# A change to a kernel

A Trainium2 kernel in Tile. Each change is traced through the code before it is run; then its result is given, and at the end why.

## The inputs

From the reference program:

~~~python
D_MODEL = 1024
BATCH = 1
SEQ = 2048
DEPTH = 1
DEC_BATCH = 1
DEC_SEQ = 64
PAST_LEN = 1024
CHUNK = 64
MIX_WIDTH = D_MODEL
HG_WIDTH = MIX_WIDTH // 2
RG_WIDTH = MIX_WIDTH - HG_WIDTH
HG_HEAD_DIM = 128
HG_HEADS = HG_WIDTH // HG_HEAD_DIM
RG_BLOCKS = 8
RG_BLOCK_DIM = RG_WIDTH // RG_BLOCKS
CONV_WIDTH = 4
RG_C = 8.0
D_FF = 4 * D_MODEL
N_MOD = 6
EPS = 1e-6
IN_WIDTH = 4 * HG_WIDTH + 2 * RG_WIDTH
kernel_name = "hymba_hgrn2_rglru_streaming_step"
_drawn_inputs = setup_inputs
def setup_inputs(seed: int = 0) -> dict:
    key = jax.random.key(seed)
    ks = jax.random.split(key, 32)
    nrm = lambda k, shape, s: jax.random.normal(k, shape, jnp.float32) * s
    a_c = jax.random.uniform(ks[0], (DEPTH, RG_WIDTH), jnp.float32, 0.9, 0.999)
    a0 = a_c ** (1.0 / RG_C)
    rg_lambda = jnp.log(a0) - jnp.log1p(-a0)
    return {
        "x_prompt": nrm(ks[1], (BATCH, SEQ, D_MODEL), 1.0),
        "x_sample": nrm(ks[2], (DEC_BATCH, DEC_SEQ, D_MODEL), 1.0),
        "c_prompt": nrm(ks[3], (BATCH, D_MODEL), 1.0),
        "c_sample": nrm(ks[4], (DEC_BATCH, D_MODEL), 1.0),
        "state_hgrn": nrm(ks[5], (DEPTH, DEC_BATCH, HG_HEADS, HG_HEAD_DIM, HG_HEAD_DIM), 0.3),
        "state_rglru": nrm(ks[6], (DEPTH, DEC_BATCH, RG_WIDTH), 0.5),
        "cache_conv": nrm(ks[7], (DEPTH, DEC_BATCH, CONV_WIDTH - 1, RG_WIDTH), 1.0),
        "hg_lb_logits": nrm(ks[8], (DEPTH + 1, HG_WIDTH), 0.5),
        "w_ada": nrm(ks[9], (DEPTH, D_MODEL, N_MOD * D_MODEL), D_MODEL ** -0.5),
        "b_ada": nrm(ks[10], (DEPTH, N_MOD * D_MODEL), 0.02),
        "w_in": nrm(ks[11], (DEPTH, D_MODEL, IN_WIDTH), D_MODEL ** -0.5),
        "hg_norm_gain": 1.0 + nrm(ks[12], (DEPTH, HG_WIDTH), 0.02),
        "conv_w": nrm(ks[13], (DEPTH, CONV_WIDTH, RG_WIDTH), CONV_WIDTH ** -0.5),
        "conv_b": nrm(ks[14], (DEPTH, RG_WIDTH), 0.02),
        "rg_wa": nrm(ks[15], (DEPTH, RG_BLOCKS, RG_BLOCK_DIM, RG_BLOCK_DIM), RG_BLOCK_DIM ** -0.5),
        "rg_ba": nrm(ks[16], (DEPTH, RG_WIDTH), 0.02),
        "rg_wx": nrm(ks[17], (DEPTH, RG_BLOCKS, RG_BLOCK_DIM, RG_BLOCK_DIM), RG_BLOCK_DIM ** -0.5),
        "rg_bx": nrm(ks[18], (DEPTH, RG_WIDTH), 0.02),
        "rg_lambda": rg_lambda,
        "w_out": nrm(ks[19], (DEPTH, MIX_WIDTH, D_MODEL), MIX_WIDTH ** -0.5),
        "w_up": nrm(ks[20], (DEPTH, D_MODEL, D_FF), D_MODEL ** -0.5),
        "w_down": nrm(ks[21], (DEPTH, D_FF, D_MODEL), D_FF ** -0.5),
        "final_gain": 1.0 + nrm(ks[22], (D_MODEL,), 0.02),
    }
def setup_inputs(seed=0):
    import zlib
    import numpy as np
    out = dict(_drawn_inputs(seed))
    spreads = {}
    factors = {'state_hgrn': 6.96,
     'hg_norm_gain': 25.142,
     'rg_ba': 8.0,
     'rg_bx': 8.0,
     'final_gain': 7.604,
     'cache_conv': 3.128}
    for name, (base, spread) in spreads.items():
        noise = np.random.default_rng([zlib.crc32(name.encode()), seed]).standard_normal(out[name].shape)
        drawn = base * np.exp(spread * noise) if base else spread * noise
        out[name] = __import__('jax').numpy.asarray(drawn.astype(out[name].dtype))
    for name, factor in factors.items():
        out[name] = (out[name] * factor).astype(out[name].dtype)
    return out
~~~

## The kernel

This version passes the check below. Parts that the changes do not touch are left out, as marked.

~~~python
from contextlib import ExitStack, contextmanager
import numpy as np
import concourse.bass as bass
import concourse.tile as tile
from concourse import mybir
from concourse._compat import with_exitstack
F32 = mybir.dt.float32
F32R = mybir.dt.float32r
I32 = mybir.dt.int32
U8 = mybir.dt.uint8
AF = mybir.ActivationFunctionType
ALU = mybir.AluOpType
AX = mybir.AxisListType
PSUM = bass.MemoryType.PSUM
DRAM = bass.MemoryType.DRAM
P = 128
D = 1024
KD = 8
DFF = 4096
NH = 4
BLK = 512
LS = 64
EPS = 1e-6
ADA = [20.5, 21.1, 18.0]
AFIN = [25.5, 26.1, 20.0]
PARTS = [0, 1, 2, 4, 3, 5]
SH1, SC1, G1, SC2, SH2, G2 = range(6)
CFG = dict(hd=2, w=6, raw=3, gr='G', f0='GGGGG', blk=32, proj='GG', proj0='GV', vo0='GG', vo='VV', up='VV', down='VV')
KX = ["u0", "w0", "w1", "u1", "w2", "w3", "u2", "u3", "w4", "u4", "w5", "u5", "u6", "u7"]
KA = [17.5, 21.7, 26.5, 31, 35.3, 39.6, 43.9, 48.2]
KW = [19.6, 22, 24.3, 26.6, 33.5, 38]
KID = [1, 0, 4, 2, 5, 6, 7, 3]
RANK = dict(p0=10, p1=12, iv=11.9, og=20, rgi=18, rgs=21.55, p2=20, p3=22, gr=24, o3=11.1, o0=7, o1=7.1, o2=11.2, os=7.4, c0=5, c1=4.0, c2=7, c3=8, cs=9, O=64)
RANKL = dict(p0=5.7, p1=8.0, iv=11.9, og=20, rgi=18, rgs=21.55, p2=21.05, p3=22, gr=24, o3=11.1, o0=7, o1=7.1, o2=8.28, os=6.3, c0=9, c1=8.0, c2=7, c3=8, cs=9, O=64)
RANK0 = dict(p0=6, p1=6.1, iv=11.9, og=16, rgi=18, rgs=21.05, p2=20, p3=26.0, gr=24, o3=14.4, o0=7, o1=7.1, o2=7.2, os=7.4, c0=7.0, c1=6, c2=12.46, c3=7.45, cs=9, O=60)
GELU_C = 1.0 / 0.044715
GELU_K = 2.0 * 0.7978845608028654 * 0.044715
def consts():
    ident = np.eye(P, dtype=np.float32)
    masks = np.zeros((P, 7, 64), np.float32)
    s = np.arange(P)[:, None]
    j = np.arange(64)[None, :]
    for l in range(7):
        hs = 1 << l
        masks[:, l] = s // hs == 2 * (j // hs)
    return ident, masks
IN_UNIT = list(range(24))
# ... lines 48 to 73 left out
    def cols(w, n):
        return w.reshape(KD, P, -1, n).transpose(2, 1, 0, 3)
# ... lines 76 to 105 left out
def hymba_step(ctx: ExitStack, tc: tile.TileContext, i: dict, o: dict):
    nc = tc.nc
    V, S, G, T, Q = nc.vector, nc.scalar, nc.gpsimd, nc.tensor, nc.sync
    SEQ = i["x_prompt"].shape[1]
    NB = SEQ // BLK
# ... lines 111 to 113 left out
    w_up, w_down = i["w_up"], i["w_down"]
    EG = dict(G=G, V=V)[CFG["gr"]]
    EP = [dict(G=G, V=V)[x] for x in CFG["proj"]]
    EP0 = [dict(G=G, V=V)[x] for x in CFG["proj0"]]
    EU = [dict(G=G, V=V)[x] for x in CFG["up"]]
    EV = [dict(G=G, V=V)[x] for x in CFG["vo"]]
    EV0 = [dict(G=G, V=V)[x] for x in CFG["vo0"]]
    ED = [dict(G=G, V=V)[x] for x in CFG["down"]]
    def pool(name, bufs, **k):
        return ctx.enter_context(tc.tile_pool(name=name, bufs=bufs, **k))
# ... lines 124 to 128 left out
    vop = pool("vop", 7)
    hdp = pool("hdp", CFG["hd"])
    xap = pool("xap", 2)
    rowp = pool("rowp", 2)
# ... lines 133 to 138 left out
    x2d = dr.tile([SEQ + LS, D], F32, name="x2d")
    gscr = dr.tile([4, D], F32, name="gscr")
    with tc.high_priority(offset=tc.cur_priority + 1000):
        cols = cst.tile([P, P], F32, name="cols")
        Q.dma_start(cols, i["small"])
        ident = cst.tile([P, P], F32, name="ident")
        Q.dma_start(ident, i["ident"])
        ones = cst.tile([P, 1], F32, name="ones")
        G.memset(ones, 1.0)
        silc = cst.tile([P, 2, KD], F32, name="silc")
        sg = cst.tile([P, 2 * KD], F32, name="silc_sg")
# ... lines 150 to 153 left out
    masks = cst.tile([P, 7, 64], U8, name="masks")
    lbt = cst.tile([P, 6, 4], F32, name="lbt")
    lb, omlb, momlb = lbt[:, 0], lbt[:, 1], lbt[:, 2]
    spt = cst.tile([P, 6, 4], F32, name="spt")
# ... lines 158 to 172 left out
        V.tensor_tensor(z, lam, w, op=ALU.min)
        S.activation(z, z, AF.Exp)
        V.tensor_scalar_max(sp8, w, 0.0)
        V.tensor_scalar(w, z, 2.0, None, op0=ALU.add)
# ... lines 177 to 185 left out
        V.tensor_scalar(sp8, sp8, 8.0, None, op0=ALU.mult)
        V.tensor_scalar(msp8, sp8, -1.0, None, op0=ALU.mult)
    def load_small():
        mraw = xap.tile([P, 7, 64], F32, tag="xa", name="mraw")
        Q.dma_start(mraw, i["masks"])
        G.tensor_copy(masks, mraw)
    Sst = cst.tile([P, NH, P], F32, name="Sst")
    carry = cst.tile([P, 4, 3], F32, name="carry")
    hcol = cst.tile([P, 4], F32, name="hcol")
    hcol_s = cst.tile([P, 4], F32, name="hcol_s")
    carry_s = cst.tile([P, 4, 3], F32, name="carry_s")
    modc = cst.tile([P, 6, 2, KD], F32, name="modc")
    def split_raw(raw, eng):
        wt = wp.tile([P, 2, 1024], F32R, tag="w", name="wt")
        S.copy(wt[:, 0], raw)
        eng.tensor_tensor(wt[:, 1], raw, wt[:, 0].bitcast(F32), op=ALU.subtract)
        return wt
    def load_raw(src, pool_=None, tag="raw", after=None):
        raw = (pool_ or rawp).tile([P, 1024], F32, tag=tag, name="raw")
        d = Q.dma_start(raw, src)
        if after is not None:
            gate(d, after)
        return raw
    kept = {}
    def keep(key):
        kept[key] = dr.tile([P, 2, 1024], F32, name="kept_" + "".join(map(str, key)))
        return kept[key]
    def load_kept(key):
        wt = wp.tile([P, 2, 1024], F32R, tag="w", name="wt")
        G.dma_start(wt, kept[key])
        return wt
    def unit(wmat, u, nco, eng, key=None, b=0):
        if key is not None and b:
            wt = load_kept((key, u))
        else:
            wt = split_raw(load_raw(wmat[u]), eng)
            if key is not None:
                (G if eng is G else Q).dma_start(keep((key, u)), wt.bitcast(F32))
        return wt.rearrange("p a (k c) -> p a k c", c=nco)
    acc0 = []
    HL = ((0, 0), (0, 1), (1, 0))
    def ada_sum(acc, raw, which, k0, n):
        for k in range(n):
            ck = silc[:, which, k0 + k:k0 + k + 1]
            if k0 + k < 2:
                V.tensor_scalar(acc[:, k % 2], raw[:, k], ck, None, op0=ALU.mult)
            else:
                V.scalar_tensor_tensor(acc[:, k % 2], raw[:, k], ck, acc[:, k % 2], op0=ALU.mult, op1=ALU.add)
    def ada_raw(src, own=False):
        raw = xap.tile([P, D], F32, tag="xa", name="raw") if own else rowp.tile([P, 1028], F32, tag="row", name="raw")[:, :1024]
        d = Q.dma_start(raw, src)
        if acc0:
            gate(d, acc0[0])
        return raw
    def ada_fin(acc, which, j):
        V.tensor_add(acc[:, 0], acc[:, 0], acc[:, 1])
        ps = pax.tile([P, 512], F32, tag="ax", name="ps_ada")
        for m in range(2):
            mm = T.matmul(ps[:, m:m + 1], lhsT=acc[:, 0, m * P:(m + 1) * P], rhs=ones, start=True, stop=True)
        V.tensor_add(modc[:, 0:2, which, j], ps[:, 0:2], cols[:, 16 + j:32 + j:8])
        return mm
    def ada_first(which):
        accs = adp.tile([P, 2, 2, 2 * P], F32, tag="ada", name="ada_acc")
        for j in range(KD):
            acc = accs[:, j % 2]
            for k0 in (0, 4):
                raw = ada_raw(w_ada1[j][:, k0:k0 + 4].rearrange("p k c -> p (k c)"))
                ada_sum(acc, raw.rearrange("p (k c) -> p k c", k=4), which, k0, 4)
                if k0 == 0 and j:
                    ada_fin(accs[:, 1 - j % 2], which, j - 1)
                yield
        ada_fin(acc, which, KD - 1)
    def ada_part(part, which, after=None, own=False):
        acc = (rowp if after else adp).tile([P, D], F32, tag="row" if after else "ada", name="ada_acc")
        for k in range(KD):
            src = w_ada2[part - 2, k]
            if after:
                raw = load_raw(src, *((vop, "vo") if k % 2 else (adp, "ada")), after[0])
            else:
                raw = ada_raw(src, own)
            ck = silc[:, which, k:k + 1]
            if k == 0:
                V.tensor_scalar(acc, raw, ck, None, op0=ALU.mult)
            else:
                V.scalar_tensor_tensor(acc, raw, ck, acc, op0=ALU.mult, op1=ALU.add)
            yield
        ps = pax.tile([P, 512], F32, tag="ax", name="ps_ada")
        for k in range(KD):
            T.matmul(ps[:, k:k + 1], lhsT=acc[:, k * P:(k + 1) * P], rhs=ones, start=True, stop=True)
        mc = modc[:, part, which]
        V.tensor_add(mc, ps[:, 0:KD], cols[:, 16 + part * 8:24 + part * 8])
        if part in (G1, G2):
            ps = pax.tile([P, 512], F32, tag="ax", name="ps_row")
            T.transpose(ps[:KD, :P], mc, ident)
            gr = smp.tile([KD, P], F32, tag="grow", name="grow", bufs=1)
            V.tensor_copy(gr, ps[:KD, :P])
            r = (part == G2) * 2 + which
            Q.dma_start(gscr[r].rearrange("(k p) -> k p", p=P), gr)
    def row_load(src, n=P, after=None):
        t = rowp.tile([P, 1028], F32, tag="row", name="row")
        t = t[:, :D]
        d = Q.dma_start(t[:n], src.partition_broadcast(n))
        if after is not None:
            gate(d, after)
        return t
    def rsqrt(ms, n, nn):
        y = smp.tile([P, 8], F32, tag="rsq", name="rsq")
        t = smp.tile([P, 8], F32, tag="rst", name="rst")
        p = smp.tile([P, 8], F32, tag="rsp", name="rsp")
# ... lines 295 to 306 left out
        V.scalar_tensor_tensor(y, p, 1.0, y, op0=ALU.add, op1=ALU.mult)
        return y
    def rms_rstd(x, junk, n):
        ss = smp.tile([P, 8], F32, tag="ss", name="ss")
        S.activation(junk[:n], x[:n], AF.Square, accum_out=ss[:n, 0:1])
        V.tensor_scalar(ss[:n, 0:1], ss[:n, 0:1], 1.0 / D, EPS, op0=ALU.mult, op1=ALU.add)
        return rsqrt(ss, n, 1)
    def norm_T(xn, hn, XT, t0, n, which, psc, psh):
        hv = hn.rearrange("p (k t) -> p k t", t=P)
        for hf in range(2):
            ps = pax.tile([P, 512], F32, tag="ax", name="ps_T")
# ... lines 318 to 328 left out
            S.copy(XT.p[0][:, ks, t0:t0 + n], hv[:, ks, :n])
            V.tensor_tensor(XT.p[1][:, ks, t0:t0 + n], hv[:, ks, :n], XT.p[0][:, ks, t0:t0 + n].bitcast(F32), op=ALU.subtract)
            if which:
                XT.pair(ks)
    class Split:
        def __init__(self, pool, tag, k, name):
            t = pool.tile([P, k, 1216], F32R, tag=tag, name=name)
            self.p, self.s = (t[:, :, 0:576], t[:, :, 640:1216]), t[:, :, 512:640]
        def op(self, q, k, a, e):
            return self.p[q][:, k, a:e]
        def both(self, k):
            return self.s[:, k]
        def pair(self, ks):
            G.tensor_copy(self.s[:, ks, LS:], self.p[1][:, ks, BLK:BLK + LS].bitcast(F32))
    def mg_tile(shape, dt, name):
        return mgp.tile(shape, dt, tag="mg", name=name)
    class Side:
        def __init__(self, name):
            self.t = [mg_tile([P, 1152], F32R, name) for _ in range(4)]
        def hi(self, k, a, e):
            return self.t[k][:, a:e]
        def lows(self, k, a, e):
            if a < BLK:
                yield 0, self.t[k][:, 640 + a:640 + min(e, BLK)]
            if e > BLK:
                a0 = max(a, BLK)
                yield a0 - a, self.t[k][:, LS + a0:LS + e]
        def op(self, q, k, a, e):
            return self.t[k][:, 640 * q + a:640 * q + e]
        def both(self, k):
            return self.t[k][:, BLK:BLK + 2 * LS]
# ... lines 360 to 362 left out
    for b in range(NB):
        B = Block()
        B.b, B.last = b, b == NB - 1
        B.ready, B.late = {}, None
        B.T = BLK + (LS if B.last else 0)
        B.pieces = [(0, 288), (288, 288)] if B.last else [(0, 512)]
        B.toks = [(t * P, P, 0, xp, b * BLK + t * P) for t in range(4)]
        if B.last:
            B.toks = B.toks + [(BLK, LS, 1, xs, 0)]
        B.order = [4, 0, 1, 2, 3] if B.last else [0, 1, 2, 3]
        B.segs = [(0, BLK, 0)] + ([(BLK, LS, 1)] if B.last else [])
        blocks.append(B)
    def rows(tok):
        return P if tok[2] else tok[1]
    def passes(tok, x, k):
        t0, n, which = tok[:3]
        if which:
            return [(x.both(k), 0), (x.both(k), 1)]
        return [(x.op(q, k, t0, t0 + n), a) for a, q in HL]
    def halves(dst, ps, n, which):
        if not which:
            return ps[:n]
        S.copy(dst, ps[n:2 * n])
        V.tensor_tensor(dst, dst, ps[:n], op=ALU.add)
        return dst
    def cuts(B):
        for p0, pn in B.pieces:
            for s0, sn, which in B.segs:
                a, e = max(p0, s0), min(p0 + pn, s0 + sn)
                if a < e:
                    yield (p0, pn), which, a, e
    def gate(dma, ins):
        tc.add_manual_dep(dma.ins, ins.ins.name,
                          mybir.DependencyInfo(mybir.DependencyClass.Sync, mybir.DependencyReason.DATA),
                          reason="late load")
    def x_load(src, n, after, row=False):
        x = rowp.tile([P, 1028], F32, tag="row", name="x_a")[:, :D] if row else xap.tile([P, D], F32, tag="xa", name="x_a")
        d = Q.dma_start(x[:n], src)
        if after is not None:
            gate(d, after)
        return x
    def phase_A1(B, after=None):
        ss = smp.tile([P, 8], F32, tag="ss", name="ss_a")
        for t in range(4):
            x = x_load(xp[B.toks[t][4]:B.toks[t][4] + P], P, after)
            S.activation(x, x, AF.Square, accum_out=ss[:, t:t + 1])
        V.tensor_scalar(ss[:, 0:4], ss[:, 0:4], 1.0 / D, EPS, op0=ALU.mult, op1=ALU.add)
        B.rs = rsqrt(ss, P, 4)
    def phase_A(B, after=None):
        B.XT = Split(xtp, "xt", KD, "XT1")
        if B.last:
            n = LS
            x = x_load(xs, n, after)
            hd = hdp.tile([P, 2560], F32, tag="hd", name="hd_a")
            rs = rms_rstd(x, hd[:, :D], n)
            V.tensor_scalar(x[:n], x[:n], rs[:n, 0:1], None, op0=ALU.mult)
            norm_T(x, hd[:, 0:D], B.XT, BLK, n, 1, SC1, SH1)
        hd = hdp.tile([P, 2560], F32, tag="hd", name="hd_a")
        ps = pax.tile([P, 512], F32, tag="ax", name="ps_rs")
        for t in range(4):
            T.matmul(ps[:, t * P:(t + 1) * P], lhsT=B.rs[:, t:t + 1].to_broadcast([P, P]), rhs=ident, start=True, stop=True)
        rb = hd[:, 0:BLK]
        S.copy(rb, ps)
        for k2 in range(4):
            x = x_load(i["x_t"][B.b, k2], P, after, k2 > 1).rearrange("p (k t) -> p k t", k=2)
            for kk in range(2):
                k = 2 * k2 + kk
                sc, sh = modc[:, SC1, 0, k:k + 1], modc[:, SH1, 0, k:k + 1]
                hi, lo = (y[:, k, :BLK] for y in B.XT.p)
                V.scalar_tensor_tensor(x[:, kk], x[:, kk], sc, rb, op0=ALU.mult, op1=ALU.mult)
                S.activation(hi, x[:, kk], AF.Identity, bias=sh)
                V.scalar_tensor_tensor(lo, x[:, kk], sh, hi.bitcast(F32), op0=ALU.add, op1=ALU.subtract)
    def phase_A0(B):
        raw = [mg_tile([P, 2, BLK], F32, "xT0") for _ in range(4)]
        B.XT = Split(xtp, "xt", KD, "XT1")
        ring = [[hdp.tile([P, 2560], F32, tag="hd", name="ada_h")[:, :2048].rearrange("p (k c) -> p k c", k=KD)]
                for _ in range(2)] + [[mg_tile([P, 4, 2 * P], F32, "ada_w") for _ in range(2)] for _ in range(2)]
        def ada_load(j):
            r = ring[j % 4]
            n = KD // len(r)
            for q, t in enumerate(r):
                Q.dma_start(t, w_ada1[j][:, q * n:q * n + n])
        xs0 = [vop.tile([P, D], F32, tag="vo", name="x_a0") for _ in range(4)]
        ss = smp.tile([P, 8], F32, tag="ss", name="ss_a0")
        def stats(t):
            r0 = B.toks[t][4]
            Q.dma_start(xs0[t], xp[r0:r0 + P])
            junk = xap.tile([P, D], F32, tag="xa", name="junk")
            S.activation(junk, xs0[t], AF.Square, accum_out=ss[:, t:t + 1])
        def tok(t, rs):
# ... lines 453 to 457 left out
            for hf in range(2):
                ps = pax.tile([P, 512], F32, tag="ax", name="ps_T0")
# ... lines 460 to 462 left out
                for q in range(2):
                    S.copy(raw[hf * 2 + q][:, :, t * P:(t + 1) * P],
                           ps[:, q * 256:q * 256 + 256].rearrange("p (q t) -> p q t", t=P))
        ws, ps = {}, {}
        units = [0, 4, 1, 5, 16, 17]
        def get(n):
            c = units[n]
            ws[c] = unit(w_in, IN_UNIT[c], P, G, "in")
            ps[c] = [pmu, pmu, pmu, pmd, pmd, pax][n].tile([P, 512], F32, tag=["mu", "mu", "mu", "md", "md", "ax"][n], name="ps_in")
# ... lines 472 to 478 left out
        def ada_at(j):
            with sec(-1, KX.index(f"u{j}") / 10 + 5):
                ada_load(j)
        for j in range(4):
            ada_at(j)
        accs = adp.tile([P, 2, 2, 2 * P], F32, tag="ada", name="ada_acc")
        def chain(j):
            with sec(-1, 10 + j):
                acc = accs[:, j % 2]
                r = ring[j % 4]
                for q, t in enumerate(r):
                    ada_sum(acc, t, 0, q * (KD // len(r)), KD // len(r))
                if j < KD - 4:
                    ada_at(j + 4)
            return acc
        def modulate(j, acc):
            with sec(-1, 10 + j):
                fin = ada_fin(acc, 0, j)
                h, sc, sh = raw[j // 2][:, j % 2], modc[:, SC1, 0, j:j + 1], modc[:, SH1, 0, j:j + 1]
                S.activation(B.XT.p[0][:, j, :BLK], h, AF.Identity, scale=sc, bias=sh)
                S.activation(h, h, AF.Identity, scale=sc, bias=sh)
                B.late = V.tensor_tensor(B.XT.p[1][:, j, :BLK], h, B.XT.p[0][:, j, :BLK].bitcast(F32), op=ALU.subtract)
            return fin
        for n in range(6):
# ... lines 503 to 505 left out
        for j, n in first_order():
            with tc.issue_after(mm.ins):
# ... lines 508 to 511 left out
                with sec(-1, 10 + j):
                    for q, (a, x) in enumerate(HL):
                        mm = T.matmul(ps[c], lhsT=ws[c][:, a, j], rhs=B.XT.p[x][:, j, :BLK],
                                      start=(j == 0 and q == 0), stop=(j == KD - 1 and q == 2))
        B.ready = {c: [p] for c, p in ps.items()}
    def proj(B, c0):
# ... lines 518 to 521 left out
        for p0, pn in B.pieces:
            ps = pmu.tile([P, 512], F32, tag="mu", name="ps_in")
            for k in range(KD):
                for q, (a, x) in enumerate(HL):
                    T.matmul(ps[:, :pn], lhsT=w[:, a, k], rhs=B.XT.p[x][:, k, p0:p0 + pn],
                             start=(k == 0 and q == 0), stop=(k == KD - 1 and q == 2))
            out.append(ps)
        return out
    def pcuts(B, pss):
        for ((p0, pn), which, a, e), in zip(cuts(B)):
            ps = pss[[x[0] for x in B.pieces].index(p0)]
            s0 = B.segs[which][0]
            yield ps[:, a - p0:e - p0], which, a - s0, e - s0
    def rg_tmp(B):
        if B.b == 0:
            return wp.tile([P, 2048], F32, tag="w", name="rgtmp")
        return rowp.tile([P, 1028], F32, tag="row", name="rgtmp")
    def rg_in(B):
        B.rg = []
        for s0, n, which in B.segs:
            r = Block()
            r.n = n
            if which == 0:
                r.X = [xap.tile([P, 2, BLK], F32, tag="xa", name="rgX") for _ in range(2)]
# ... lines 546 to 550 left out
            else:
                t = adp.tile([P, D], F32, tag="ada", name="rg_s")
# ... lines 553 to 556 left out
                r.carry, r.hcol, r.first = carry_s, hcol_s, False
            B.rg.append(r)
        for c in range(4):
            pss = proj(B, 4 * BLK + c * P)
# ... lines 561 to 568 left out
            for which, r in enumerate(B.rg):
                n = r.n
                if which:
                    G.tensor_copy(r.pad[:, 0:3], cols[:, 108 + c:120:4])
                elif r.first:
                    G.memset(r.pad[:, 0:3], 0.0)
                else:
# ... lines 576 to 581 left out
                for m, dst in enumerate((r.R[c], r.X[c])):
                    ps = pax.tile([P, 512], F32, tag="ax", name="ps_rg")
                    T.matmul(ps[:, :n], lhsT=B.rgw[:, c, m], rhs=r.xc, start=True, stop=True)
                    ba = 84 + 4 * m + c
                    B.sig = S.activation(dst, ps[:, :n], AF.Sigmoid, bias=cols[:, ba:ba + 1])
                V.tensor_mul(r.X[c], r.X[c], r.xc)
    def rg_scan(B):
        with tc.issue_after(B.sig.ins):
            for r in B.rg:
                for c in range(4):
                    S.activation(r.TH[c], r.R[c], AF.Tanh, scale=sp8[:, c:c + 1])
                    S.activation(r.R[c], r.R[c], AF.Exp, scale=msp8[:, c:c + 1])
                    ps = pax.tile([P, 512], F32, tag="ax", name="ps_sq")
# ... lines 595 to 605 left out
    def rg_out(B):
        for c in range(4):
            pss = proj(B, 5 * BLK + c * P)
            hd = rg_tmp(B)
            for psv, which, a, e in pcuts(B, pss):
# ... lines 611 to 616 left out
                V.tensor_mul(u, u, xx)
            mh = B.mix[1].hi(c, 0, B.T)
            S.copy(mh, hd[:, :B.T])
            for q, ml in B.mix[1].lows(c, 0, B.T):
                n = ml.shape[1]
                B.gl = EG.tensor_tensor(ml, hd[:, q:q + n], mh[:, q:q + n].bitcast(F32), op=ALU.subtract)
    def hg_vo(B, m):
        if m == 0:
            B.vo = [vop.tile([P, 2, 512], F32, tag="vo", name="vo") for _ in B.toks]
            B.rgw = vop.tile([P, 4, 2, P], F32, tag="vo", name="rgw")
            Q.dma_start(B.rgw.rearrange("p c m n -> p (c m n)"), i["rg_w"])
            if B.last:
                B.Ss = vop.tile([P, 2 * NH, P], F32, tag="vo", name="Sst_s")[:, :NH]
                Q.dma_start(B.Ss, i["state_hgrn"][0, 0].rearrange("h d v -> d h v"))
        for hf in range(2):
            c0 = (2 + m) * 512 + hf * 256
            ws = [unit(w_in, IN_UNIT[c0 // P] + u, 256, (EV if B.b else EV0)[u], "in", B.b) for u in range(2)]
            for ti, (t0, n, which, _, _) in enumerate(B.toks):
                ps = pmu.tile([P, 512], F32, tag="mu", name="ps_vo")
                ops = [(k, l, a) for k in range(KD) for l, a in passes(B.toks[ti], B.XT, k)]
                for q, (k, l, a) in enumerate(ops):
                    T.matmul(ps[:rows(B.toks[ti]), :256], lhsT=l, rhs=ws[k // 4][:, a, k % 4],
                             start=(q == 0), stop=(q == len(ops) - 1))
                dst = B.vo[ti][:n, m, hf * 256:hf * 256 + 256]
                if which:
                    halves(dst, ps[:, :256], n, which)
                    if m:
                        S.activation(ps[:n, :256], dst, AF.Sigmoid)
                        V.tensor_mul(dst, dst, ps[:n, :256])
                elif m == 0:
                    B.iv = S.copy(dst, ps[:n, :256])
                else:
                    S.activation(dst, ps[:n, :256], AF.Sigmoid)
                    B.og = V.tensor_mul(dst, dst, ps[:n, :256])
    def hg_group(B, tile_, n, C, which):
        g = Block()
        g.base = tile_
        g.n, g.C, g.nch, g.which = n, C, n // C, which
        g.QP, g.KS, g.PT, g.QT, g.FG = (tile_[:, q * n:(q + 1) * n] for q in range(5))
        g.kh = tile_[:, 4 * n:4 * n + g.nch * P]
        return g
    def hg_proj(B, h):
        pq = proj(B, h * P)
        pf = proj(B, 512 + h * P)
        g = hg_group(B, hdp.tile([P, 2560], F32, tag="hd", name="hd_h"), BLK, P, 0)
        g.heads = [h] * 4
        B.hg[h] = g
        if B.last and h == 0:
            B.hg[NH] = hg_group(B, wp.tile([P, 2048], F32, tag="w", name="hg_s"), NH * LS, LS, 1)
# ... lines 666 to 675 left out
    def hg_chunks(B, g):
        C, nch, n = g.C, g.nch, g.n
        g.v = [B.vo[4]] * NH if g.which else B.vo[:4]
        QP, KS, FG, QT, PT = g.QP, g.KS, g.FG, g.QT, g.PT
        for h in sorted(set(g.heads)):
# ... lines 681 to 685 left out
        ps = pax.tile([P, 512], F32, tag="ax", name="ps_dg")
        for c in range(nch):
            T.matmul(ps[:C, c * C:c * C + C], lhsT=KS[:, c * C:c * C + C], rhs=QT[:, c * C:c * C + C], start=True, stop=True)
        V.tensor_tensor(
            PT[:C].rearrange("p (c t) -> p c t", t=C), ps[:C, :n].rearrange("p (c t) -> p c t", t=C),
# ... lines 691 to 694 left out
        while (1 << l) < C:
            hs = 1 << l
            nb = n // (2 * hs)
            ps = pax.tile([P, 512], F32, tag="ax", name="ps_lv")
# ... lines 699 to 701 left out
            for c in range(nch):
                if hs >= CFG["blk"]:
                    for j in range(bc):
                        r0 = 2 * hs * j
                        T.matmul(ps[r0:r0 + hs, c * hs:c * hs + hs], lhsT=kv[:, c * bc + j, 0],
                                 rhs=qv[:, c * bc + j, 1], start=True, stop=True)
                else:
                    T.matmul(ps[:C, c * C // 2:(c + 1) * C // 2].rearrange("p (b h) -> p b h", h=hs),
                             lhsT=KS[:, c * C:c * C + C],
                             rhs=qv[:, c * bc:(c + 1) * bc, 1], start=True, stop=True)
            tv = tot[:, :2 * nb].rearrange("p (b two) -> p b two", two=2)
            V.tensor_tensor(qv[:, :, 1], qv[:, :, 1], tv[:, :, 0:1].to_broadcast([P, nb, hs]), op=ALU.mult)
# ... lines 714 to 728 left out
        ps = pax.tile([P, 512], F32, tag="ax", name="ps_kT")
# ... lines 730 to 734 left out
        psS = pax.tile([P, 512], F32, tag="ax", name="ps_dS")
        for c in range(nch):
            T.matmul(psS[:, c * P:c * P + P], lhsT=khat[:C, c * P:c * P + P], rhs=vh[c], start=True, stop=True)
        pso = pax.tile([P, 512], F32, tag="ax", name="ps_o")
        st = None
        for c in range(nch):
            h = g.heads[c]
            if g.which:
                st = B.Ss[:, h]
            elif c == 0 and B.b:
                st = Sst[:, h]
            po = pso[:C, c * P:c * P + P]
            if st is not None:
                T.matmul(po, lhsT=QP[:, c * C:c * C + C], rhs=st, start=True, stop=False)
            T.matmul(po, lhsT=PT[:C, c * C:c * C + C], rhs=vh[c], start=st is None, stop=True)
            if g.which:
                dst = B.Ss[:, h]
# ... lines 752 to 760 left out
        ms = smp.tile([P, 8], F32, tag="ss", name="ms_o")
# ... lines 762 to 769 left out
        ps = pax.tile([P, 512], F32, tag="ax", name="ps_oT")
        for c in range(nch):
            T.transpose(ps[:, c * C:c * C + C], om[:C, c * P:c * P + P], ident[:C, :C])
        for h in sorted(set(g.heads)):
# ... lines 774 to 776 left out
            m0 = BLK if g.which else 0
            mh = B.mix[0].hi(h, m0, m0 + nn)
            (_, ml), = B.mix[0].lows(h, m0, m0 + nn)
            S.activation(mh, ps[:, c0:c0 + nn], AF.Copy, scale=gn)
            V.scalar_tensor_tensor(ml, ps[:, c0:c0 + nn], gn, mh.bitcast(F32), op0=ALU.mult, op1=ALU.subtract)
    def phase_O(B):
        kid = KID
        rows_g = {}
        for t in B.toks:
            if t[2] not in rows_g:
                rows_g[t[2]] = row_load(gscr[t[2]], t[1], B.gl)
        B.XT = Split(xtp, "xt", KD, "XT2")
        B.x2 = []
        for t0, n, which, src, r0 in B.toks:
            x = vop.tile([P, D], F32, tag="vo", name="x2")
            gate(Q.dma_start(x[:n], src[r0:r0 + n]), B.og)
            B.x2.append(x)
        for half in range(2):
            ws = {}
# ... lines 796 to 798 left out
            for ti, (t0, n, which, src, r0) in enumerate(B.toks):
                ps = pmd.tile([P, 512], F32, tag="md", name="ps_y")
# ... lines 801 to 804 left out
                hd = hdp.tile([P, 2560], F32, tag="hd", name="hd_o")
# ... lines 806 to 816 left out
    def sums_of(B, hd):
        sv = hd[:, :2304].rearrange("p (c t) -> p c t", t=576)
        (A11, A12), (A21, A22) = [[sv[:, 2 * k:2 * k + 2, 256 * h:256 * h + 256] for k in range(2)] for h in range(2)]
        op = {}
        def split(n, raw):
            t = mg_tile([P, 2, 2, 256], F32R, "g" + n)
            op[n] = t[:, 0], t[:, 1]
            S.copy(t[:, 0], raw)
            return V.tensor_tensor(t[:, 1], raw, t[:, 0].bitcast(F32), op=ALU.subtract)
        split("A11", A11)
        split("A12", A12)
        split("A22", A22)
        V.tensor_tensor(A22, A21, A22, op=ALU.add)
        split("S1", A22)
        V.tensor_tensor(A21, A11, A21, op=ALU.subtract)
        V.tensor_tensor(A11, A22, A11, op=ALU.subtract)
        V.tensor_tensor(A12, A12, A11, op=ALU.subtract)
        split("S4", A12)
        split("S2", A11)
        B.ulast = split("S3", A21)
        if B.last:
            f = mg_tile([P, 4, 2, P], F32R, "gs")
            f01 = f[:, 0:2].rearrange("p f c t -> p (f c) t")
            ss = sv[:, :, BLK:BLK + LS]
            S.copy(f01[:, :, :LS], ss)
            G.tensor_tensor(f01[:, :, LS:], ss, f01[:, :, :LS].bitcast(F32), op=ALU.subtract)
            hi, lo = f[:, 2, :, :LS], f[:, 2, :, LS:]
            G.tensor_tensor(ss[:, 0:2], ss[:, 0:2], ss[:, 2:4], op=ALU.add)
            S.copy(hi, ss[:, 0:2])
            G.tensor_tensor(lo, ss[:, 0:2], hi.bitcast(F32), op=ALU.subtract)
            S.mul(f[:, 3], f[:, 0].bitcast(F32), -1.0)
            op["s"] = f
        return op
    def phase_U(B, g):
        plain = B.b == 0 or B.last and g == DFF // 512 - 1
        gt = Side("gt") if plain else None
        hd = hdp.tile([P, 2560], F32, tag="hd", name="hd_u")
        pieces = B.pieces
        if g == 0 and len(pieces) == 1:
            pieces = [(0, 256), (256, 256)]
        ws = {}
        if g == 0:
            todo = [(c, p) for p in pieces for c in range(4)]
        else:
            todo = [(c, p) for c in range(4) for p in pieces]
        for c, (p0, pn) in todo:
            if c not in ws:
                ws[c] = unit(w_up, g * 4 + c, P, EU[c % 2])
            w = ws[c]
            ps = pmu.tile([P, 512], F32, tag="mu", name="ps_u")
            for k in range(KD):
                for q, (a, x) in enumerate(HL):
                    T.matmul(ps[:, :pn], lhsT=w[:, a, k], rhs=B.XT.p[x][:, k, p0:p0 + pn],
                             start=(k == 0 and q == 0), stop=(k == KD - 1 and q == 2))
            r = hd[:, c * 576 + p0:c * 576 + p0 + pn]
            S.activation(r, ps[:, :pn], AF.Relu)
            if not plain:
                S.activation(r, r, AF.Square)
                continue
            gh = gt.hi(c, p0, p0 + pn)
            S.activation(gh, r, AF.Square)
            V.tensor_mul(r, r, r)
            for q, gl in gt.lows(c, p0, p0 + pn):
                n = gl.shape[1]
                B.ulast = V.tensor_tensor(gl, r[:, q:q + n], gh[:, q:q + n].bitcast(F32), op=ALU.subtract)
        return gt if plain else sums_of(B, hd)
    def down_units(g):
        out = []
        for n in (0, 1, "T1", 3, "T2", "T3", "T4"):
            if isinstance(n, str):
                out.append(load_kept((n, g)))
            else:
                out.append(split_raw(load_raw(w_down[g * 4 + n]), V))
        return [t.rearrange("p a (c n) -> p a c n", c=2) for t in out]
    def phase_D0(B, g, gt):
        lastg = g == DFF // 512 - 1
        if g == 0:
            B.acc = [vop.tile([P, D], F32, tag="vo", name="acc") for _ in range(4)]
        ws = {}
        for half, ti in [(h, t) for t in range(4) for h in range(2)] if lastg else [(h, t) for h in range(2) for t in range(4)]:
            if half not in ws:
                ws[half] = [unit(w_down, g * 4 + half * 2 + u, 512, ED[u]) for u in range(2)]
            sl = slice(half * 512, half * 512 + 512)
            ps = pmd.tile([P, 512], F32, tag="md", name="ps_d")
            ops = [(c, l, a) for c in range(4) for l, a in passes(B.toks[ti], gt, c)]
            for q, (c, l, a) in enumerate(ops):
                T.matmul(ps, lhsT=l, rhs=ws[half][c // 2][:, a, c % 2], start=(q == 0), stop=(q == len(ops) - 1))
            ac = B.acc[ti][:, sl]
            if g == 0:
                acc0[:] = [S.copy(ac, ps)]
            else:
                V.tensor_tensor(ac, ac, ps, op=ALU.add)
    def weight_sums(g):
        r11, r12, r21 = (vop.tile([P, D], F32, tag="vo", name="T_raw") for _ in range(3))
        r22 = rowp.tile([P, 1028], F32, tag="row", name="T_raw")[:, :D]
        for n, r in ((0, r11), (2, r12), (3, r22), (1, r21)):
            gate(G.dma_start(r, w_down[g * 4 + n]), acc0[0])
        for n, d, x, y in (("T1", r11, r12, r11), ("T3", r12, r22, r12), ("T2", r22, r22, r11), ("T4", r21, r21, r22)):
            G.tensor_tensor(d, x, y, op=ALU.subtract)
        for n, r in (("T1", r11), ("T3", r12), ("T2", r22), ("T4", r21)):
            hi = rowp.tile([P, 1028], F32R, tag="row", name="T_hi")[:, :D]
            G.tensor_copy(hi, r)
            k = keep((n, g))
            G.dma_start(k[:, 0], hi.bitcast(F32))
            G.tensor_tensor(r, r, hi.bitcast(F32), op=ALU.subtract)
            G.dma_start(k[:, 1], r)
    def phase_W(B, g, op):
        if g == 0:
            B.acc = [vop.tile([P, D], F32, tag="vo", name="acc") for _ in range(4)]
            B.accM = {n: vop.tile([P, 2, 512], F32, tag="vo", name="accM") for n in (1, 6, 7)}
            if B.last:
                B.acc.append(adp.tile([P, D], F32, tag="ada", name="acc_s"))
        ws = down_units(g)
        M = {n: [B.accM[n][:, t] for t in range(2)] for n in (1, 6, 7)}
        for n, ti, half in ((2, 0, 0), (3, 0, 1), (4, 2, 0), (5, 2, 1)):
            M[n] = [B.acc[ti + t][:, half * 512:half * 512 + 512] for t in range(2)]
        def evac(dst, ps):
            if g == 0:
                return S.copy(dst, ps)
            return V.tensor_tensor(dst, dst, ps, op=ALU.add)
        pools = ((pmd, "md"), (pax, "ax"))
        for q, (n, x, wi) in enumerate(((1, "A11", 0), (2, "A12", 1), (5, "S1", 2), (3, "S4", 3), (6, "S2", 4),
                                        (7, "S3", 5), (4, "A22", 6))):
            pool_, tag = pools[q % 2]
            w = ws[wi]
            for t in range(2):
                ps = pool_.tile([P, 512], F32, tag=tag, name="ps_d")
                ops = [(c, y, a) for c in range(2) for a, y in HL]
                for k, (c, y, a) in enumerate(ops):
                    T.matmul(ps, lhsT=op[x][y][:, c, t * P:(t + 1) * P], rhs=w[:, a, c],
                             start=(k == 0), stop=(k == len(ops) - 1))
                last = evac(M[n][t], ps)
                if g == 0 and q == 0:
                    acc0[:] = [last]
            if B.last and wi in (0, 1, 3, 5):
                half, form = {0: (0, 0), 1: (0, 1), 3: (1, 2), 5: (1, 3)}[wi]
                if form % 2 == 0:
                    ps_s = pmu.tile([P, 512], F32, tag="mu", name="ps_s")
                for k in range(4):
                    T.matmul(ps_s, lhsT=op["s"][:, form, k // 2], rhs=w[:, k % 2, k // 2],
                             start=(form % 2 == 0 and k == 0), stop=(form % 2 == 1 and k == 3))
                if form % 2:
                    evac(B.acc[4][:, half * 512:half * 512 + 512], ps_s)
    def combine(B):
        def add(d, s):
            V.tensor_tensor(d, d, s, op=ALU.add)
        M1, M6, M7 = (B.accM[n] for n in (1, 6, 7))
        lo, hi = slice(0, 512), slice(512, 1024)
        for t in range(2):
            add(B.acc[t][:, lo], M1[:, t])
        add(M6, M1)
        for t in range(2):
            add(B.acc[t][:, hi], B.acc[2 + t][:, hi])
            add(B.acc[t][:, hi], M6[:, t])
        add(M7, M6)
        for t in range(2):
            av = B.acc[2 + t].rearrange("p (h c) -> p h c", h=2)
            add(av, M7[:, t].unsqueeze(1).to_broadcast([P, 2, 512]))
    def phase_E(B):
        fg, g2 = row_load(i["final_gain"], P, B.ulast), row_load(gscr[2], P, B.ulast)
        ss = smp.tile([P, 8], F32, tag="ss", name="ss_e")
        for t2 in range(2):
            for t in (2 * t2, 2 * t2 + 1):
                x2 = phase_F0(B, t, g2)
                S.activation(x2, B.acc[t], AF.Square, accum_out=ss[:, t:t + 1])
            s2 = ss[:, 2 * t2:2 * t2 + 2]
            V.tensor_scalar(s2, s2, 1.0 / D, EPS, op0=ALU.mult, op1=ALU.add)
            rs = rsqrt(s2, P, 2)
            for q in range(2):
                ac = B.acc[2 * t2 + q]
                r0 = B.toks[2 * t2 + q][4]
                V.scalar_tensor_tensor(ac, ac, rs[:, q:q + 1], fg, op0=ALU.mult, op1=ALU.mult)
                Q.dma_start(o["y_prompt"][0, r0:r0 + P], ac)
    def phase_D(B, g, gt):
# ... lines 991 to 994 left out
        for ti, half in [(ti, half) for ti in B.order for half in range(2)]:
            if half not in ws:
                ws[half] = [unit(w_down, g * 4 + half * 2 + u, 512, ED[u]) for u in range(2)]
            sl = slice(half * 512, half * 512 + 512)
            t0, n, which, src, r0 = B.toks[ti]
            ac = B.acc[ti]
            if half == 0:
                ss = smp.tile([P, 8], F32, tag="ss", name="ss_f")
                hd = hdp.tile([P, 2560], F32, tag="hd", name="hd_f")
                phase_F0(B, ti, rows2[which])
            ps = pmd.tile([P, 512], F32, tag="md", name="ps_d")
# ... lines 1006 to 1014 left out
    def phase_F0(B, ti, g2):
        t0, n, which, src, r0 = B.toks[ti]
        ac = B.acc[ti]
        x2 = xap.tile([P, D], F32, tag="xa", name="x2r")
        d0 = SEQ if which else r0
        gate(Q.dma_start(x2[:n], x2d[d0:d0 + n]), B.ulast)
        if which:
            hs = xap.tile([P, D], F32, tag="xa", name="hs")
# ... lines 1023 to 1027 left out
    def phase_F(B, ti, fg, ss):
        t0, n, which, src, r0 = B.toks[ti]
        ac = B.acc[ti]
        V.tensor_add(ss[:n, 0:1], ss[:n, 0:1], ss[:n, 1:2])
        V.tensor_scalar(ss[:n, 0:1], ss[:n, 0:1], 1.0 / D, EPS, op0=ALU.mult, op1=ALU.add)
        rs = rsqrt(ss, n, 1)
        dst = o["y_sample"][0] if which else o["y_prompt"][0, r0:r0 + n]
        for sl in (slice(0, 512), slice(512, 1024)):
            V.scalar_tensor_tensor(ac[:n, sl], ac[:n, sl], rs[:n, 0:1], fg[:n, sl], op0=ALU.mult, op1=ALU.mult)
            Q.dma_start(dst[:, sl], ac[:n, sl])
    def run(gens, n):
        while n and gens:
            n -= 1
            if next(gens[0], 0) == 0:
                gens.pop(0)
    def rank_of(b):
        return RANKL if b == NB - 1 else RANK if b else RANK0
    @contextmanager
    def sec(b, rank):
        base = 1000000 * (b + 1) + int(1000 * (rank_of(b)[rank] if isinstance(rank, str) else rank))
        with tc.high_priority(offset=tc.cur_priority - base):
            yield
    def hg_mix(B, h, ra, rb):
        it = hg_chunks(B, B.hg[h])
        with sec(B.b, ra):
            next(it)
        with sec(B.b, rb):
            for _ in it:
                pass
    ivl = []
    ada_p = [ada_part(p, 0, None if blocks[0].last else ivl) for p in range(2, 5)]
    ada_0 = [ada_part(G2, 0, own=True)]
    ada_s = [ada_first(1)] + [ada_part(p, 1) for p in range(2, 6)]
    if blocks[0].last:
        run([ada_first(0)] + ada_0, 99)
        run(ada_s, 99)
        phase_A(blocks[0])
    else:
        phase_A0(blocks[0])
    with sec(-1, 500):
        load_small()
        with tc.issue_after(blocks[0].late.ins) if blocks[0].late else ExitStack():
            gate_consts()
    for B in blocks:
        b = B.b
        B.hg = {}
        B.mix = [Side("mix")]
        if b:
            with sec(b, "p0"):
                hg_proj(B, 0)
        with sec(b, "iv"):
            hg_vo(B, 0)
            ivl.append(B.iv)
        with sec(b, "og"):
            hg_vo(B, 1)
        for h in range(2):
            if h or not b:
                with sec(b, f"p{h}"):
                    hg_proj(B, h)
# ... lines 1087 to 1091 left out
        for h in range(2, 4):
            with sec(b, f"p{h}"):
                hg_proj(B, h)
            hg_mix(B, h, f"c{h}", f"o{h}")
        if B.last:
            hg_mix(B, NH, "cs", "os")
        if ada_p:
            for n in range(3):
                with sec(b, ADA[n]):
                    run(ada_p, 8)
                with sec(b, AFIN[n]):
                    next(ada_p.pop(0), None)
        B.mix.append(Side("mix"))
        with sec(b, "gr"):
            rg_out(B)
        if B.last:
            Q.dma_start(o["S_p"][0, 0].rearrange("h d v -> d h v"), Sst)
            Q.dma_start(o["S_s"][0, 0].rearrange("h d v -> d h v"), B.Ss)
# ... lines 1110 to 1113 left out
                    Q.dma_start(o["cb_p"][0, 0, :, c * P:(c + 1) * P].rearrange("j p -> p j"), carry[:, c])
                    Q.dma_start(o["cb_s"][0, 0, :, c * P:(c + 1) * P].rearrange("j p -> p j"), carry_s[:, c])
        with sec(b, "O"):
            phase_O(B)
        NG = DFF // 512
        gts = []
        for g in range(NG):
            if B.last and g == NG - 1:
                with sec(b, 177):
                    phase_W(B, g - 1, gts[g - 1])
                with sec(b, 178):
                    combine(B)
            with sec(b, 110 + 10 * g):
                gts.append(phase_U(B, g))
            if g == 5 and not B.last:
                with sec(b, 161):
                    phase_A1(blocks[b + 1], B.ulast)
            if g == NG - 1 and not B.last:
                with sec(b, 182):
                    phase_A(blocks[b + 1])
            if g and not (B.last and g == NG - 1):
                with sec(b, 115 + 10 * g):
                    (phase_W if b else phase_D0)(B, g - 1, gts[g - 1])
                with sec(b, 116 + 10 * g):
                    if b == 0:
                        weight_sums(g - 1)
                        if g < 5:
                            run(ada_0, 2 + (g == 4))
                    elif g < 7 and not B.last:
                        run(ada_s, 5)
        with sec(b, 195):
            (phase_D if B.last else phase_W if b else phase_D0)(B, NG - 1, gts[NG - 1])
            if b == 0:
                weight_sums(NG - 1)
        if not B.last:
            with sec(b, 196):
                if b:
                    combine(B)
            with sec(b + 1, 4.5):
                phase_E(B)
def out_specs(seq):
    return [("y_prompt", (1, seq, D)), ("y_sample", (1, LS, D)), ("S_p", (1, 1, NH, P, P)),
            ("h_p", (1, 1, 512)), ("cb_p", (1, 1, 3, 512)), ("S_s", (1, 1, NH, P, P)),
            ("h_s", (1, 1, 512)), ("cb_s", (1, 1, 3, 512))]
def kernel(**inputs):
    import concourse.bacc as _bacc
    from concourse.bass_utils import run_bass_kernel_spmd as _run
    nc = _bacc.Bacc("TRN2", target_bir_lowering=False, num_devices=1)
    arrays, ins, outs = {}, {}, {}
    for name, a in layout(inputs).items():
        arrays[f"in_{name}_dram"] = a
        ins[name] = nc.dram_tensor(f"in_{name}_dram", a.shape, mybir.dt.from_np(a.dtype), kind="ExternalInput").ap()
    specs = out_specs(inputs["x_prompt"].shape[1])
    for name, shape in specs:
        outs[name] = nc.dram_tensor(f"out_{name}_dram", shape, F32, kind="ExternalOutput").ap()
    with tile.TileContext(nc) as tc:
        hymba_step(tc, ins, outs)
    r = _run(nc, [arrays], core_ids=[0])
    return tuple(r.results[0][f"out_{name}_dram"] for name, _ in specs)
~~~

## The check

Each version is built for the chip and then run in the instruction-level simulator with its race detector on. The run must end, and the outputs must be finite and agree with the reference within bounds. A version can fail by a data race, a semaphore race, a deadlock, NaN or inf, wrong values, a read of memory that it has not written, or a refusal by the build. The simulator fills memory that was never written with NaN and refuses most reads of bytes that still belong to an earlier tile. Tile gives a tile its slot at its first write; tiles of one tag take their slots in the order in which the code first writes them, while other ready work may be reordered; a deadlock over slots is found when the kernel is built.

## Change 1, to the kernel above

~~~diff
--- before.py
+++ after.py
@@ -881,13 +881,23 @@
                 B.ulast = V.tensor_tensor(gl, r[:, q:q + n], gh[:, q:q + n].bitcast(F32), op=ALU.subtract)
         return gt if plain else sums_of(B, hd)
     def down_units(g):
-        out = []
-        for n in (0, 1, "T1", 3, "T2", "T3", "T4"):
-            if isinstance(n, str):
-                out.append(load_kept((n, g)))
-            else:
-                out.append(split_raw(load_raw(w_down[g * 4 + n]), V))
-        return [t.rearrange("p a (c n) -> p a c n", c=2) for t in out]
+        u = g * 4
+        r11, r21 = load_raw(w_down[u]), load_raw(w_down[u + 1])
+        r12, r22 = (rowp.tile([P, 1028], F32, tag="row", name="raw")[:, :D] for _ in range(2))
+        Q.dma_start(r12, w_down[u + 2])
+        Q.dma_start(r22, w_down[u + 3])
+        def sub(d, x, y):
+            V.tensor_tensor(d, x, y, op=ALU.subtract)
+        w11 = split_raw(r11, V)
+        w21 = split_raw(r21, V)
+        sub(r11, r12, r11)
+        t1 = split_raw(r11, V)
+        w22 = split_raw(r22, V)
+        sub(r12, r22, r12)
+        sub(r22, r22, r11)
+        sub(r21, r21, r22)
+        t2, t3, t4 = (split_raw(r, V) for r in (r22, r12, r21))
+        return [t.rearrange("p a (c n) -> p a c n", c=2) for t in (w11, w21, t1, w22, t2, t3, t4)]
     def phase_D0(B, g, gt):
         lastg = g == DFF // 512 - 1
         if g == 0:
@@ -906,20 +916,6 @@
                 acc0[:] = [S.copy(ac, ps)]
             else:
                 V.tensor_tensor(ac, ac, ps, op=ALU.add)
-    def weight_sums(g):
-        r11, r12, r21 = (vop.tile([P, D], F32, tag="vo", name="T_raw") for _ in range(3))
-        r22 = rowp.tile([P, 1028], F32, tag="row", name="T_raw")[:, :D]
-        for n, r in ((0, r11), (2, r12), (3, r22), (1, r21)):
-            gate(G.dma_start(r, w_down[g * 4 + n]), acc0[0])
-        for n, d, x, y in (("T1", r11, r12, r11), ("T3", r12, r22, r12), ("T2", r22, r22, r11), ("T4", r21, r21, r22)):
-            G.tensor_tensor(d, x, y, op=ALU.subtract)
-        for n, r in (("T1", r11), ("T3", r12), ("T2", r22), ("T4", r21)):
-            hi = rowp.tile([P, 1028], F32R, tag="row", name="T_hi")[:, :D]
-            G.tensor_copy(hi, r)
-            k = keep((n, g))
-            G.dma_start(k[:, 0], hi.bitcast(F32))
-            G.tensor_tensor(r, r, hi.bitcast(F32), op=ALU.subtract)
-            G.dma_start(k[:, 1], r)
     def phase_W(B, g, op):
         if g == 0:
             B.acc = [vop.tile([P, D], F32, tag="vo", name="acc") for _ in range(4)]
@@ -1056,10 +1052,9 @@
                 pass
     ivl = []
     ada_p = [ada_part(p, 0, None if blocks[0].last else ivl) for p in range(2, 5)]
-    ada_0 = [ada_part(G2, 0, own=True)]
-    ada_s = [ada_first(1)] + [ada_part(p, 1) for p in range(2, 6)]
+    ada_s = [ada_part(G2, 0), ada_first(1)] + [ada_part(p, 1) for p in range(2, 6)]
     if blocks[0].last:
-        run([ada_first(0)] + ada_0, 99)
+        run([ada_first(0)], 99)
         run(ada_s, 99)
         phase_A(blocks[0])
     else:
@@ -1135,16 +1130,10 @@
                 with sec(b, 115 + 10 * g):
                     (phase_W if b else phase_D0)(B, g - 1, gts[g - 1])
                 with sec(b, 116 + 10 * g):
-                    if b == 0:
-                        weight_sums(g - 1)
-                        if g < 5:
-                            run(ada_0, 2 + (g == 4))
-                    elif g < 7 and not B.last:
-                        run(ada_s, 5)
+                    if b == 0 and g < 7:
+                        run(ada_s, 11)
         with sec(b, 195):
             (phase_D if B.last else phase_W if b else phase_D0)(B, NG - 1, gts[NG - 1])
-            if b == 0:
-                weight_sums(NG - 1)
         if not B.last:
             with sec(b, 196):
                 if b:
~~~

### Trace

1. The diff, hunk by hunk.
   - `down_units`: for blocks b > 0, the seven weight operands are formed in place. It uses two `raw` slots (`raw=3`), two `row` slots (`rowp` has 2), seven `w` tiles (`w=6`), Vector subtractions, and sync-queue loads of `w_down[u]` to `w_down[u+3]`.
   - `weight_sums` is deleted: three `vo` tiles, `row` tiles, gpsimd DMAs and the kept DRAM tiles T1 to T4.
   - `ada_s` now starts with `ada_part(G2, 0)`, with `own` left False, so its raws move from tag `xa` to tag `row`. `ada_0` goes.
   - The main loop runs `run(ada_s, 11)` in block 0 for g = 1..6, and the two `weight_sums` calls vanish.

2. Algebra of `down_units`. The old code had T1 = r12 − r11, T3 = r22 − r12, T2 = r22 − T1, T4 = r21 − T2, with r11, r21, r12, r22 at offsets 0, 1, 2, 3. The new loads use the same offsets.
   - `sub(r11, r12, r11)` leaves T1 in r11. `w11` was split earlier, so the original r11 is already consumed.
   - `sub(r12, r22, r12)` gives T3 from untouched r22 and r12.
   - `sub(r22, r22, r11)` gives r22 − T1 = T2; `w22` was split earlier.
   - `sub(r21, r21, r22)` gives r21 − T2 = T4; `w21` was split earlier.
   
   The splits `(r22, r12, r21)` are T2, T3, T4, and the returned tuple is w11, w21, T1, w22, T2, T3, T4. `phase_W` indexes 0..6 in the old order (0, 1, T1, 3, T2, T3, T4). The values match.

3. Are the in-place writes ordered? Each tile is a pool tile, and Tile tracks its read and write history. The `S.copy(wt[:, 0], raw)` of `w22` on ScalarE reads r22 before the Vector overwrite, so that WAR pair gets a semaphore. The same holds for r11 and r21. The Trainium skill warns that DRAIN does not make a same-engine read-after-write safe on VectorE; here `sub(r22, …, r11)` followed by `sub(r21, r21, r22)` is such a pair, and it is a RAW edge on one tile that Tile records.

4. Legality. `tensor_tensor` on Vector takes F32 SBUF operands, all starting at partition 0, so the quadrant hang does not arise. Output to `wt[:, 1]` is F32R, as `split_raw` already writes. `r12` is `[:, :D]` of a 1028-wide tile: 1024 columns are loaded and only those are read. The loads match `load_raw`'s `[P, 1024]` shape.

5. Do seven `w` tiles in six slots stall forever? The seventh, t4, needs a free slot. w11 is read only by the A11 matmuls and, in the last block, the `wi == 0` small matmuls. Those need `op`, w11 and PSUM, never t4. Tile's scheduler places t4's copy only after that release, so ScalarE is not parked ahead of an evacuation it needs. r21 stays held until t4 is split, and no A11 matmul reads r21. The third `raw` slot may go to the next `phase_U` load, whose `wt` comes after t4 in tag order; t4 does not need that slot. No cycle.

6. The `row` tag: both slots are held by r12 and r22. Who comes before them? In block b > 0, W(0) follows `rg_tmp` and phase_O's `rows_g`, which the visible order finishes before g = 1. From W(1) to W(5) the predecessors are the previous W's rows, freed by its t2 and t3 splits.

7. The critical place is g = 7 in blocks 1 and 2. Code order is U(7), then `phase_A(blocks[b+1])`, whose `x_load(…, k2 > 1)` takes two `row` tiles, then W(6). So W(6) now waits for phase_A's rows. Can phase_A in turn wait for W(6)? It needs three things.
   - An `xt` slot: at worst freed when U(7)'s matmuls have read XT2.
   - An `hd` slot: hd=2, so `hd_a` follows hd_u(6), which `sums_of(6)` frees.
   - `B.rs`, from phase_A1 at g = 5.

   `sums_of(6)` needs `mg` tiles, at worst those of W(5), whose rows precede phase_A's. U(7)'s matmuls need hd_u(7), taken from hd_u(5), and `w` tiles placed before W(6)'s. Only `sums_of(7)` could wait on W(6) for `mg`, and phase_A reads nothing of it. For the block before the last, phase_A takes two `hd_a` tiles; the second can reuse the first's slot after `norm_T`. The chain is acyclic.

8. Later `row` users: W(7) follows W(6); then `phase_E` takes fg and g2, after W(7) in both code and rank (195 before the next block's 4.5). In the last block W(6) sits at 177, before `phase_D`. The row loads inside phase_D are partly left out; they come after W(6)'s rows and the order among themselves is unchanged.

9. `run(ada_s, 11)`. `ada_part` takes 9 nexts (8 yields and the finish), `ada_first` takes 17, and four further parts take 36: 62 in all. Calls at g = 1..6 give 66. A yield is None, and `None == 0` is False, so only exhaustion pops. Every modulation is complete before block 1.

10. Consumers of those values. `gscr[2]` is written when `ada_part(G2, 0)` ends on the ninth next of g = 1. Block 0's `row_load(gscr[2], …)` in phase_E comes after the g loop, and it is a tracked DRAM tile. The `modc` sample columns are first needed by the last block's phase_A, in block 2. `silc` is a start-up constant that block 0 already uses for `which = 0`.

11. `ada_raw` gating: at g = 1, `phase_D0(B, 0, …)` runs first and sets `acc0[:] = [S.copy(ac, ps)]`, so the gate names an earlier instruction. In block 0, D0 and U use no `row` tile; raws are consumed one by one by Vector. phase_A's rows come at g = 7, after the last raw. The `ada` tag holds one accumulator at a time here, after `ada_p` has finished with its raws.

12. What went with `weight_sums`? Its kept keys `("T1", g)` and so on had one printed reader, the old `down_units`, now rewritten. `load_kept` remains for `("in", u)`, whose writer `keep((key, u))` in block 0 is unchanged. No bare name `ada_0` remains in the printed lines, and `run([ada_first(0)], 99)` is not taken with NB = 4. Pool sizes do not grow.

13. Weighing. No fault was found: values agree, slot waits are acyclic, and the generators finish in time. The riskiest new access is r12/r22 taking both `row` slots behind phase_A's rows at g = 7; it is closed by phase_A needing only `sums_of(6)` and U(7)'s matmuls. Hidden pool sizes and phase_D's row loads leave a small residue. The forecast is a pass.

Verdict before the run: it passes the check (chance of passing: 87 in 100).

### Result

The version passed the check. It also gave the right result on a Trainium2 chip.

## Why change 1 passed

A near version produced NaN or inf:

~~~text
NonfiniteError: gscr_100 has 65536 nan elements, 100%
~~~

From that version to this one:

~~~diff
--- before.py
+++ after.py
@@ -1132,5 +1132,5 @@
                 with sec(b, 116 + 10 * g):
                     if b == 0 and g < 7:
-                        run(ada_s, 9)
+                        run(ada_s, 11)
         with sec(b, 195):
             (phase_D if B.last else phase_W if b else phase_D0)(B, NG - 1, gts[NG - 1])
~~~

The near version broke at the generator budget. The rule comes from the code: `run` spends one `next` per count and pops a generator only when it is exhausted.

An `ada_part` costs 9 (eight yields and the finishing call). `ada_first` costs 17. `ada_s` holds `ada_part(G2, 0)`, `ada_first(1)` and parts 2 to 5, which is 9 + 17 + 36 = 62. The line `if b == 0 and g < 7:` runs for g = 1..6, and no printed line drains `ada_s` later when NB = 4. `run(ada_s, 11)` gives 66, so the last part finishes.

With `run(ada_s, 9)` there are 54. After G2 for the prompt, `ada_first(1)` and parts 2, 3 and 4 (53), one step of part 5 remains to spend. Part 5 is `G2` for the sample; its finish would write `gscr[r]` with r = 3. That row stays unwritten, and the simulator fills it with NaN. The message fits: 65536 = 64 × 1024, `LS` broadcast rows of `D`, all NaN. The reader is likely the sample row load of `phase_D`, which is left out.

The Vector rewrite in `down_units` keeps the old T1 to T4: r11, r21 and r22 are split before they are overwritten, and r12, which needs no split as a raw, is overwritten only after T1 has read it.

The trace in hindsight. The forecast was right. Step 9 decided it: 9 + 17 + 36 = 62 against 66, and the near version's 54 shows that this count carries the result. Step 2's algebra also recounts correctly. No conclusion is false here, but step 7's list of three needs is short: `phase_A` also takes `xa` tiles and the `ax` tile `ps_rs`, which the code writes before W(6). Step 10 followed `gscr[2]` and the sample `modc` columns but left out `gscr[3]`, the row that the near version lost. Step 13 named the `row` slots as the riskiest access; the evidence points to the generator budget instead. Step 8 rested on left-out lines of `phase_D`, and steps 5 to 7 and 11 on pool sizes not all printed; the pass settles their deadlock doubts for the build.

To carry over. When a change moves generator work into another loop, add up every `next` the generators need, including the one that runs the code after the last yield, and compare it with calls times count; then name the last result written and its reader.
